# A change to a kernel

A Trainium2 kernel in Tile. Each change is traced through the code before it is run; then its result is given, and at the end why.

## The inputs

From the reference program:

~~~python
D_MODEL = 2048
BATCH = 1
SEQ = 256
DEPTH = 2
DEC_BATCH = 8
DEC_SEQ = 4
PAST_LEN = 2048
PAGE_SIZE = 128
S5_WIDTH = D_MODEL // 2
CONV_WIDTH = D_MODEL - S5_WIDTH
S5_GROUP_CH = 16
S5_GROUPS = S5_WIDTH // S5_GROUP_CH
S5_STATE = 64
IN_COLS = S5_WIDTH + 2 * CONV_WIDTH
CONV_K = 31
D_FF = (11 * D_MODEL) // 4
FFN_K = 3
PE_DIM = 256
LN_EPS = 1e-5
DT_MIN = 1e-3
DT_MAX = 1e-1
ALPHA = (2.0 * DEPTH) ** 0.25
BETA = (8.0 * DEPTH) ** -0.25
kernel_name = "hymba_s5_conformer_convffn_deepnorm_step"
~~~

The reference program's inputs, by name, type and shape:

~~~text
x_prompt: float32 [1, 256, 2048]
x_sample: float32 [8, 4, 2048]
state_s5_re: float32 [2, 8, 64, 64]
state_s5_im: float32 [2, 8, 64, 64]
cache_conv: float32 [2, 8, 30, 1024]
cache_ffn_conv: float32 [2, 8, 2, 11264]
p_prompt: float32 [2, 1, 256, 256]
p_sample: float32 [2, 8, 4, 256]
w_in: float32 [2, 2048, 3072]
s5_lam_re: float32 [2, 64, 64]
s5_lam_im: float32 [2, 64, 64]
s5_log_dt: float32 [2, 64]
s5_b_re: float32 [2, 64, 64, 16]
s5_b_im: float32 [2, 64, 64, 16]
s5_c_re: float32 [2, 64, 16, 64]
s5_c_im: float32 [2, 64, 16, 64]
s5_d: float32 [2, 64, 16]
s5_w_glu: float32 [2, 1024, 1024]
conv_w: float32 [2, 31, 1024]
conv_b: float32 [2, 1024]
conv_ln_g: float32 [2, 1024]
conv_ln_b: float32 [2, 1024]
w_out: float32 [2, 2048, 2048]
ln1_g: float32 [2, 2048]
ln1_b: float32 [2, 2048]
ffn_w_up: float32 [2, 2048, 11264]
ffn_conv_w: float32 [2, 3, 11264]
ffn_conv_b: float32 [2, 11264]
ffn_w_down: float32 [2, 5632, 2048]
ln2_g: float32 [2, 2048]
ln2_b: float32 [2, 2048]
pe_w: float32 [2, 256, 2048]
pe_w_gate: float32 [2, 2048, 2048]
ln3_g: float32 [2, 2048]
ln3_b: float32 [2, 2048]
~~~

## The kernel

This version passes the check below. Parts that the changes do not touch are left out, as marked.

~~~python
from contextlib import ExitStack
import concourse.bass as bass
import concourse.tile as tile
from concourse import mybir
from concourse.masks import make_identity
F32 = mybir.dt.float32
F32R = mybir.dt.float32r
I32 = mybir.dt.int32
AF = mybir.ActivationFunctionType
OP = mybir.AluOpType
P = 128
DM = 2048
KD = DM // P
SEQ = 256
NB = 8
NT = 4
TOK = SEQ + NB * NT
DEPTH = 2
GROUPS = 64
ST = 64
CIN = 16
NPAIR = GROUPS // 2
S5C = 8
CVC = 8
CK = 31
FF = 44
FH = (15, 15, 14)
PEK = 2
EPS = 1e-5
ALPHA = (2.0 * DEPTH) ** 0.25
CW = 30 + SEQ + 1
CS = CK - 1 + NT + 1
CBW = CW + NB * CS
STW = CBW - 3
EW = 2 + SEQ + NB * 6
TG = TOK // 3
STEP = 4
NCH = TOK // STEP
UB = 8
SB = 8
SPLIT_AHEAD = 2
RAW_BUFS = 4
SUB_BUFS = 5
LO_BUFS = 4
RATE = (1.05, 0.9)
SETUP_RATE = 3
BANK = 1400.0
TICK = 2
U_LAG = 8000.0
BACK_LAG = 7000.0
LOAD_LAG = 8000.0
PS_LAG = 1500.0
PJ_LAG = 6000.0
Q_LAG = 3000.0
W1 = 8
MEAN = 4
B_LAG = 6000.0
M0_LAG = 8000.0
L0_LAG = 4000.0
LOOK = 1
EV_GAP = 10
NATIVE = 10
U_AT = {1: [4], 2: [5], 5: [6]}
U_END = 7
V_CUT = (6, 9)
PRM = {}
_o = 0
for _n, _w in (("ln1_g", 16), ("ln1_b", 16), ("ln2_g", 16), ("ln2_b", 16),
               ("conv_b", 8), ("conv_ln_g", 8), ("conv_ln_b", 8), ("s5_d", 8),
               ("ffn_conv_w0", 88), ("ffn_conv_w1", 88), ("ffn_conv_w2", 88), ("ffn_conv_b", 88)):
    PRM[_n] = _o
    _o += _w
NPRM = _o
NMIX = PRM["ffn_conv_w0"]
EPARTS = ((0, 1), (2, 3, 4, 5), (6, 7), (8, 9), (10, 11, 12, 13), (14, 15))
def _order(mat, ms, ks, g):
    ms, ks = list(ms), list(ks)
    out = [(mat, k, m) for k in ks for m in ms[:g]]
    for m in ms[g:]:
        out += [(mat, k, m) for k in ks]
    return out
def layer_phases():
    ph = [("u0", _order("w_in", range(4), range(KD), 4))]
    for j in range(CVC):
        ph.append((f"p{j}", _order("w_in", [8 + j, 16 + j], range(KD), 0)))
        if j in U_AT:
            ph.append((f"v{j}", _order("w_in", U_AT[j], range(KD), 0)))
    ph.append(("vz", _order("w_in", [U_END], range(KD), 0)))
    ph.append(("oc", _order("w_out", range(KD), range(8, KD), 5)))
    ph.append(("g", _order("s5_w_glu", range(8), range(8), 4)))
    ph.append(("os", _order("w_out", range(KD), range(8), 5)))
    for z, ms in enumerate(EPARTS[:3]):
        ph.append((f"e{z}", _order("pe_w", ms, range(PEK), 0)))
    j0 = 0
    for h, n in enumerate(FH):
        ms = [m for j in range(j0, j0 + n) for m in (j, FF + j)]
        ph.append((f"up{h}", _order("ffn_w_up", ms, range(KD), 5 if h == 0 else 0)))
        ks = list(range(j0, j0 + n))
        dn = [("ffn_w_down", k, m) for m in (0, 1) for k in ks[:-2]]
        dn += [("ffn_w_down", k, m) for m in (0, 1) for k in ks[-2:]]
        dn += _order("ffn_w_down", range(2, KD), ks, 0)
        ph.append((f"dn{h}", dn))
        j0 += n
    for z, ms in enumerate(EPARTS[3:]):
        ph.append((f"e{3 + z}", _order("pe_w", ms, range(PEK), 0)))
    ph.append(("pg", _order("pe_w_gate", range(KD), range(KD), 5)))
    return ph
PHASES = layer_phases()
NBLK = sum(len(b) for _, b in PHASES)
NUNIT = NBLK // UB
assert NUNIT * UB == NBLK
class Meter:
    def __init__(self, core, eng):
        self.core, self.eng = core, eng
    def __getattr__(self, name):
        f = getattr(self.eng, name)
        def call(out, *args, **kw):
            n = 1
            for d in out.shape[1:]:
                n *= d
            self.core.dve_t += 70.0 + n / 0.96
            return f(out, *args, **kw)
        return call
class Pair:
    def __init__(self, *t):
        self.t = t
    def __getitem__(self, ix):
        return self.t[ix[1]]
class Core:
    def __init__(self, tc, a, ctx):
        self.tc, self.nc, self.a, self.ctx = tc, tc.nc, a, ctx
        self.V = Meter(self, tc.nc.vector)
        self.pe_t = self.pe_l = self.dve_t = 0.0
        self.scan = None
        self.rate = SETUP_RATE
        self.bg = []
        self.late, self.timed = [], []
        self.evq, self.ev_pos, self.acc_n = [], 0, 0
        self.lz, self.lz_n = None, 0
        self.pos = 0
        self.next_dma = 0
        self.next_hi = 0
        self.next_lo = 0
        self.raw = {}
        self.sub = {}
        self.nblk = DEPTH * NBLK
    def stream_dma(self, upto):
        upto = min(upto, self.nblk // UB - 1)
        while self.next_dma <= upto:
            u = self.next_dma
            t = self.wp.tile([P, UB * P], F32, tag="wraw", name="wraw", bufs=RAW_BUFS)
            self.nc.sync.dma_start(t, self.a["wts"][u])
            self.raw[u] = t
            self.next_dma += 1
    def stream_hi(self, upto):
        upto = min(upto, self.nblk // SB - 1)
        while self.next_hi <= upto:
# ... lines 158 to 165 left out
            hi = self.wp.tile([P, SB * P], F32R, tag="whi", name="whi", bufs=SUB_BUFS)
# ... lines 167 to 169 left out
    def stream_lo(self, upto):
        upto = min(upto, self.nblk // SB - 1)
        while self.next_lo <= upto:
# ... lines 173 to 177 left out
            lo = self.wp.tile([P, SB * P], F32R, tag="wlo", name="wlo", bufs=LO_BUFS)
            self.V.tensor_tensor(lo, self.raw.pop(s), self.sub[s][0].bitcast(F32), OP.subtract)
            self.sub[s].append(lo)
            self.next_lo += 1
            self.stream_dma(s + RAW_BUFS)
    def next_block(self):
        s, o = divmod(self.pos, SB)
        if o == 0:
            ahead = min(SPLIT_AHEAD, s)
# ... lines 187 to 189 left out
        if o % TICK == 0:
            if s < NATIVE:
                self.need(2 * s + o // 4)
            self.tick()
        self.pos += 1
        return [w[:, o * P:(o + 1) * P] for w in self.sub[s]]
    def start(self, gen, rate):
        b = [gen, rate, 0.0]
        self.bg.append(b)
        return b
    def defer(self, n, fn):
        self.late.append([n, fn])
    def at(self, ns, fn):
        self.timed.append((self.pe_t + ns, fn))
    def run_timed(self, force=False):
        for x in list(self.timed):
            if force or x[0] <= self.pe_t:
                self.timed.remove(x)
                x[1]()
    def flush(self):
        while self.late:
            self.late.pop(0)[1]()
    def tick(self):
        for x in self.late:
            x[0] -= 1
        while self.late and self.late[0][0] <= 0:
            self.late.pop(0)[1]()
        self.run_timed()
        if self.scan:
            self.scan[2] = min(self.scan[2] + self.rate * (self.pe_t - self.pe_l), BANK)
            while self.scan and self.scan[2] > 0 and self.step(self.scan):
                pass
        self.pe_l = self.pe_t
        for b in list(self.bg):
            if b is self.scan:
                continue
            b[2] = min(b[2] + b[1], 2 * b[1])
            while b[2] > 0 and self.step(b):
                pass
    def step(self, b):
# ... lines 230 to 232 left out
        except StopIteration:
            if b in self.bg:
                self.bg.remove(b)
            if b is self.scan:
                self.scan = None
            return False
        if cost is None:
            return False
        b[2] -= self.dve_t - t if b is self.scan else cost
        return True
    def finish(self, b):
        while b in self.bg:
            self.step(b)
            self.run_timed(True)
    def among(self, gens):
        while gens:
            for g in list(gens):
                try:
                    x = next(g)
                except StopIteration:
                    gens.remove(g)
                    break
                if x is not None:
                    yield x
                    break
            else:
                yield None
    def pipeline(self, n, stages):
        last = max(d for d, _ in stages)
        for t in range(n + last):
            for d, f in stages:
                if 0 <= t - d < n:
                    f(t - d)
            if t >= last:
                yield
    def lazy(self, gen):
        self.lz, self.lz_n = gen, 0
    def need(self, k):
        while self.lz is not None and self.lz_n <= k + LOOK:
            try:
                next(self.lz)
                self.lz_n += 1
            except StopIteration:
                self.lz = None
    def acc_tile(self):
        while self.evq and self.evq[0][0] <= self.acc_n - 5:
            self.evict()
        self.acc_n += 1
        return self.ps.tile([P, 512], F32, tag="acc", name="acc", bufs=5)
    def evict(self):
        self.evq.pop(0)[1]()
        self.ev_pos = self.pos
    def sums(self, blocks):
        tot = {}
        for _, k, m in blocks:
            tot[m] = tot.get(m, 0) + 1
        return tot, {m: 0 for m in tot}, {}
    def run(self, blocks, xs, evac, sums=None, wide=False):
        nc = self.nc
        tot, seen, accs = sums or self.sums(blocks)
        k0, pend = blocks[0][1], []
        for _, k, m in blocks:
            if pend and k != k0:
                for out, w, xl in pend:
                    nc.tensor.matmul(out, w, xl, start=False, stop=False)
                pend = []
            w = self.next_block()
            if m not in accs:
                if wide and len(accs) == 4:
                    accs[m] = (1 << 30, self.ps.tile([P, 512], F32, tag="one", name="acc5", bufs=1))
                else:
                    t = self.acc_tile()
                    accs[m] = (self.acc_n, t)
            out = accs[m][1][:, :TOK]
            n = seen[m]
            first, last = n == 0, n == tot[m] - 1
            if len(w) == 1:
                self.pe_t += 485.0
                nc.tensor.matmul(out, w[0], self.x32[k], start=first, stop=last)
            else:
                xh, xl = xs(k)
                self.pe_t += 400.0
                nc.tensor.matmul(out, w[0], xh, start=first, stop=False)
                if k == k0 and not last and (pend or not seen[m]):
                    nc.tensor.matmul(out, w[1], xh, start=False, stop=False)
                    pend.append((out, w[0], xl))
                else:
                    nc.tensor.matmul(out, w[0], xl, start=False, stop=False)
                    nc.tensor.matmul(out, w[1], xh, start=False, stop=last)
            seen[m] += 1
            if last:
                a, t = accs.pop(m)
                self.evq.append((a, lambda m=m, t=t: evac(m, t[:, :TOK])))
            if self.evq and self.pos - self.ev_pos >= EV_GAP:
                self.evict()
        while self.evq:
            self.evict()
    def strips(self, out, w, x, start, stop):
        for b in range(4):
            c = slice(32 * b, 32 * b + 32)
            self.nc.tensor.matmul(out[c], w[:, c], x, start=start, stop=stop, tile_position=(0, 32 * b))
    def ln_begin(self, n):
        return {"n": n, "i": 0}
    def ln_tile(self, tag, bufs=1):
        return self.lp.tile([P, TOK], F32, tag=tag, name=tag, bufs=bufs)
    def ln_banks(self, st, n):
        if st["n"] != DM:
            return [self.acc_tile() for _ in range(n)]
        t = self.ps.tile([P, 2, 512], F32, tag="two", name="lnp", bufs=1)
        return [t[:, i] for i in range(n)]
    def ln_acc(self, st, v, last=False):
        nc = self.nc
        i = st["i"]
        st["i"] += 1
        if i == 0:
            def mean():
                cps = self.ln_banks(st, 1)[0]
                nc.tensor.matmul(cps[:, :TOK], self.ones_1, v, start=True, stop=True)
                st["c"], st["s1"], st["s2"] = self.ln_tile("ln_c"), self.ln_tile("ln_s1"), self.ln_tile("ln_s2")
                nc.scalar.activation(st["c"], cps[:, :TOK], AF.Copy, scale=1.0 / P)
                st["v0"] = v
            def first():
                self.V.tensor_tensor(v, v, st["c"], OP.subtract)
                nc.scalar.activation(st["s2"], v, AF.Square)
            self.defer(st.get("mean", 2) if st["n"] == DM else MEAN, mean)
            self.defer(2, first)
            return
        def shift():
            if not (last and st.get("pre")):
                self.V.tensor_tensor(v, v, st["c"], OP.subtract)
            st["q"] = self.ln_tile("ln_q", 1)
            nc.scalar.activation(st["q"], v, AF.Square)
        def add():
            if last:
                st["tail"] = (v, st["q"])
                return
            self.V.tensor_tensor(st["s1"], st["v0"] if i == 1 else st["s1"], v, OP.add)
            self.V.tensor_tensor(st["s2"], st["s2"], st["q"], OP.add)
        self.defer(1, shift)
        self.defer(2, add)
    def ln_pre(self, st, v, scale=1.0):
        def pre():
            st["pre"] = True
            self.V.scalar_tensor_tensor(v, v, scale, st["c"], op0=OP.mult, op1=OP.subtract)
        self.defer(3, pre)
    def ln_finish(self, st, fill=None, keep=False, subs=()):
        nc = self.nc
        fill = fill or (lambda i: None)
        V = self.V
        full, col = self.ones_d, self.ones_d[:, 0:1]
# ... lines 383 to 387 left out
        def stats(k, i, v):
            for z in range(3):
                nc.tensor.matmul(b0[:TG, 3 * i + z:3 * i + z + 1], v[:, TG * z:TG * z + TG], col,
                                 start=(k + i + z == 0), stop=(k + i + z == 4))
        stats(0, 0, st["s1"])
        stats(0, 1, st["s2"])
        nc.tensor.matmul(b1[:, :TOK], full, st["s1"], start=True, stop=False)
        fill(0)
        stats(1, 0, tail[0])
        nc.tensor.matmul(b1[:, :TOK], full, tail[0], start=False, stop=True)
        stats(1, 1, tail[1])
        q, t, w = [self.lp.tile([TG, 3], F32, tag=f"ln_n{k}", name=f"ln_n{k}", bufs=1) for k in range(3)]
        e = self.lp.tile([TG, 6], F32, tag="ln_ne", name="ln_ne", bufs=1)
        yi = self.lp.tile([TG, 3], I32, tag="ln_ni", name="ln_ni", bufs=1)
        subs = list(subs)
        def sub(n=1):
            while subs and n:
                subs.pop(0)()
                n -= 1
# ... lines 407 to 434 left out
        dg = self.lp.tile([TG, 3, TG], F32, tag="ln_dg", name="ln_dg", bufs=1)
# ... lines 436 to 439 left out
        nc.tensor.matmul(b0[:, 8:8 + TOK], self.ones_1[:TG], dg.rearrange("p z t -> p (z t)"),
                         start=True, stop=True)
        if keep:
            for k, n in (("md", "ln_s1"), ("r", "ln_s2")):
# ... lines 444 to 446 left out
    def ln_sub(self, st, v):
        nc = self.nc
        self.V.tensor_tensor(v, v, st["md"], OP.subtract)
    def ln_scale(self, st, v):
        t = self.ln_tile("ln_d", 2)
        self.V.tensor_tensor(t, v, st["r"], OP.mult)
        return t
    def split_hi(self, k, src, scale=1.0):
        self.nc.scalar.activation(self.xh[k], src, AF.Copy, scale=scale)
    def split_lo(self, k, src, scale=1.0):
        if scale == 1.0:
            self.V.tensor_tensor(self.xl[k], src, self.xh[k].bitcast(F32), OP.subtract)
        else:
            self.V.scalar_tensor_tensor(self.xl[k], src, scale, self.xh[k].bitcast(F32),
                                                op0=OP.mult, op1=OP.subtract)
    def split_x(self, k, src, scale=1.0):
        self.split_hi(k, src, scale)
        self.split_lo(k, src, scale)
    def xs(self, k):
        self.need(k)
        return self.xh[k], self.xl[k]
    def prm(self, name, i):
        if name in ("ln3_g", "ln3_b"):
            return self.ln3[:, self.layer, int(name == "ln3_b"), i:i + 1]
        o = PRM[name] + i
        if o >= NMIX:
            return self.parf[:, o - NMIX:o - NMIX + 1]
        return self.par[:, o:o + 1]
    def ln_layer(self, st, which, fill=None):
        nc = self.nc
        early = 2 if which == 3 else 2
        self.ln_finish(st, fill, subs=[lambda m=m: self.ln_sub(st, self.x32[m]) for m in range(early)])
        gb = [(self.prm(f"ln{which}_g", m), self.prm(f"ln{which}_b", m)) for m in range(KD)]
        def norm(m):
            t = self.ln_scale(st, self.x32[m])
            g, b = gb[m]
            nc.scalar.activation(self.xh[m], t, AF.Identity, bias=b, scale=g)
            nc.scalar.activation(self.x32[m], t, AF.Identity, bias=b, scale=g)
        def low(m):
            self.V.tensor_tensor(self.xl[m], self.x32[m], self.xh[m].bitcast(F32), OP.subtract)
        self.lazy(self.pipeline(KD, ((2, norm), (3, low), (0, lambda m: m < early or self.ln_sub(st, self.x32[m])))))
        self.need(-LOOK)
        if fill:
            fill(2)
    def setup(self, mp):
        nc, a = self.nc, self.a
        C = DEPTH * NPAIR
        V = self.V
# ... lines 495 to 497 left out
        def tl(w=C):
            k = -(-w // C)
            while used[0] + k > room[0][1]:
                room.pop(0)
                used[0] = 0
            o = used[0] * C
            used[0] += k
            return room[0][0][:, o:o + w]
# ... lines 506 to 508 left out
        MG = 12582912.0
        def exp_parts(x, y, n, r, acc, si):
            V.tensor_scalar(y, x, -87.0, 88.0, op0=OP.max, op1=OP.min)
            V.tensor_scalar(n, y, 1.4426950408889634, MG, op0=OP.mult, op1=OP.add)
            V.tensor_scalar(n, n, -MG, None, op0=OP.add)
            V.scalar_tensor_tensor(r, n, -0.693145751953125, y, op0=OP.mult, op1=OP.add)
            V.scalar_tensor_tensor(r, n, -1.4286068203094172e-06, r, op0=OP.mult, op1=OP.add)
            V.tensor_scalar(acc, r, 1.0 / 40320.0, None, op0=OP.mult)
            for f in (5040.0, 720.0, 120.0, 24.0, 6.0, 2.0, 1.0):
                V.scalar_tensor_tensor(acc, acc, 1.0 / f, r, op0=OP.add, op1=OP.mult)
            V.tensor_scalar(si.bitcast(I32), n, 127.0, 8388608.0, op0=OP.add, op1=OP.mult)
            return acc, si
# ... lines 521 to 529 left out
        thr = mp.tile([P, C], F32R, tag="yw", name="thr", bufs=1)
# ... lines 531 to 585 left out
        def cmul(o, x, y, n):
            w = [u[:, :n] for u in u1]
            y = [v.rearrange("p (k c) -> p k c", k=1).to_broadcast([P, n, C]) for v in y]
            V.tensor_tensor(w[0], x[0], y[0], OP.mult)
            V.tensor_tensor(w[1], x[1], y[1], OP.mult)
            V.tensor_tensor(o[0], w[0], w[1], OP.subtract)
            V.tensor_tensor(w[0], x[0], y[1], OP.mult)
            V.tensor_tensor(w[1], x[1], y[0], OP.mult)
            V.tensor_tensor(o[1], w[0], w[1], OP.add)
# ... lines 595 to 602 left out
        tp = self.ps.tile([P, 512], F32, tag="one", name="tp", bufs=1)
        for s in range(4):
            for i in range(2):
                for g in range(2):
                    h = slice(g * ST, (g + 1) * ST)
                    lhs = self.q[h, i] if s == 3 else qs[i][h, 2 - s]
                    o = (2 * s + i) * ST
                    nc.tensor.matmul(tp[h, o:o + ST], lhs, self.ident[h, h], start=True, stop=True,
                                     tile_position=(g * ST, g * ST))
        self.pe_t += 1700.0
# ... lines 613 to 617 left out
    def wait(self, ns):
        t = self.pe_t + ns
        for _ in range(40):
            if self.pe_t >= t:
                return
            yield None
    def until(self, t):
        yield from self.wait(t - self.pe_t)
    def stack_tile(self, mp):
        return mp.tile([P, 4, STW], F32, tag="stack", name="stack", bufs=1)
    def s5(self, l, mp):
        nc, a = self.nc, self.a
        V, G = self.V, nc.gpsimd
        N4 = 4 * NCH
        def once(n, shp):
            return mp.tile(shp, F32, name=n, tag=n, bufs=1)
# ... lines 634 to 641 left out
        H = once("hin", [P, 2, 4, NCH])
# ... lines 643 to 647 left out
        def cols(c):
            return slice(l * NPAIR + 4 * c, l * NPAIR + 4 * c + 4)
        def work(shp):
            while finals:
                finals.pop(0)()
            n = 1
            for d in shp[1:]:
                n *= d
            t = mp.tile([P, 2 * N4], F32, tag="sw", name="sw", bufs=4)[:, :n]
            if len(shp) == 3:
                return t.rearrange("p (a b) -> p a b", b=shp[2])
            return t.rearrange("p (a b c) -> p a b c", b=shp[2], c=shp[3])
        def initial():
            hw = mp.tile([P, NPAIR, NB], F32, name="hw", tag="yw")
            shp = [P, NPAIR, NB]
            sl = slice(l * NPAIR, (l + 1) * NPAIR)
            ar, ai = [self.aP[:, i, 3, sl].rearrange("p (c o) -> p c o", o=1).to_broadcast(shp) for i in range(2)]
            fr, fi = fin[:, :, 0, 1:], fin[:, :, 1, 1:]
            G.tensor_tensor(fr, h0[:, :, 0], ar, OP.mult)
            G.tensor_tensor(hw, h0[:, :, 1], ai, OP.mult)
            G.tensor_tensor(fr, fr, hw, OP.subtract)
            G.tensor_tensor(fi, h0[:, :, 1], ar, OP.mult)
            G.tensor_tensor(hw, h0[:, :, 0], ai, OP.mult)
            G.tensor_tensor(fi, fi, hw, OP.add)
        def load_b(c, eng):
            bt = mp.tile([P, 4, 2, ST], F32, name="sbt", tag="sbt", bufs=1)
            eng.dma_start(bt, a["s5b"][l, c])
            return bt
        def load_e(c, eng, bt=None):
            bt = bt or load_b(c, eng)
            qb = mp.tile([P, 4, 2, ST], F32, name="sqb", tag="sqb", bufs=1)
            for q in range(4):
                w = self.qd[l * NPAIR + 4 * c + q].rearrange("s g w -> (s g) w")
                src = bass.AP(tensor=w.tensor, offset=w.offset, ap=[[P, 8], [0, CIN], [1, P]])
                eng.dma_start(qb[:, q].rearrange("p i s -> p (i s)"), src)
            return bt, qb
        def load_o(c, eng):
            cc = mp.tile([P, 4, 2, CIN], F32, name="scc", tag="scc", bufs=1)
            eng.dma_start(cc, a["s5c"][l][:, 4 * c:4 * c + 4])
            bc = mp.tile([P, 4, 2, CIN], F32, name="sbc", tag="sbc", bufs=1)
            eng.dma_start(bc, a["s5bs"][l][:, 4 * c:4 * c + 4])
            return cc, bc
        def load_u(c):
            us = mp.tile([P, 4, NCH], F32, name="ust", tag="ust", bufs=2)
            d = self.u_d[c][0].rearrange("(q c) s n -> c q s n", q=4)
            for s in range(4):
                nc.sync.dma_start(us[32 * s:32 * s + 32], d[:, :, s])
            return us
# ... lines 696 to 708 left out
        def make_o(c, cc, bc):
# ... lines 710 to 736 left out
            while state["y"]:
                yield None
            state["k"] = True
            kps = self.ps.tile([P, 512], F32, tag="one", name="kps", bufs=1)
            self.pe_t += 400.0
# ... lines 742 to 747 left out
            for g in range(2):
                nc.scalar.activation(kp[:, 3:7, g], kv, AF.Copy, scale=self.mask2[:, g:g + 1])
            self.at(PS_LAG + 500.0, lambda: state.update(k=False))
            yield None
            k0 = kp[:, 3].rearrange("p g o -> p (g o)")
            V.scalar_tensor_tensor(k0, self.eye, self.prm("s5_d", c), k0, op0=OP.mult, op1=OP.add)
            kd = self.dp.tile([P, 7 * 2 * CIN], F32, tag="k_d", name="k_d", bufs=2)
# ... lines 755 to 763 left out
            def back():
                for s in range(4):
                    nc.sync.dma_start(tm[32 * s:32 * s + 32], kw[:, :, (3 - s) * 32:(3 - s) * 32 + P])
                self.at(LOAD_LAG, lambda: state.update(o=c))
            self.at(BACK_LAG, back)
        def tables(c):
            tb = mp.tile([P, 2, N4], I32, tag="stb", name="stb", bufs=1)
# ... lines 771 to 780 left out
            f = tb.bitcast(F32)
            self.at(2500.0, lambda: nc.scalar.activation(f, tb, AF.Sin, scale=6.283185307179586 / 4294967296.0))
            return f
        def inject(us):
            v = self.ps.tile([P, 2, 512], F32, tag="two", name="bu", bufs=1)
            self.pe_t += 1000.0
            for q in range(4):
                for i in range(2):
                    self.strips(v[:, i, q * NCH:(q + 1) * NCH], em[:, q, i], us[:, q], True, True)
            return v
        def scan(c, v, tb):
            shp = [P, 2, N4]
            cosb, sinb = [tb[:, k:k + 1].to_broadcast(shp) for k in range(2)]
            A, B = work(shp), work(shp)
# ... lines 795 to 816 left out
            def final():
                f = fin[:, 4 * c:4 * c + 4]
                G.tensor_tensor(f[:, :, 0, 0:1], Bv[:, 0, :, e - 1:e], Av[:, 1, :, e - 1:e], OP.subtract)
                G.tensor_tensor(f[:, :, 1, 0:1], Av[:, 0, :, e - 1:e], Bv[:, 1, :, e - 1:e], OP.add)
                for i in range(2):
                    G.tensor_tensor(f[:, :, i, 1:], f[:, :, i, 1:], Bv[:, i, :, e:], OP.add)
            finals.append(final)
        def project(c, us):
            y = self.ps.tile([P, 512], F32, tag="one", name="y", bufs=1)
            self.pe_t += 1500.0
            for q in range(4):
                o = y[:, q * NCH:(q + 1) * NCH]
                self.strips(o, tm[:, q], us[:, q], True, False)
                self.strips(o, om[:, q, 0], H[:, 0, q], False, False)
                self.strips(o, om[:, q, 1], H[:, 1, q], False, True)
            return y
        def gelu(c, y):
            y5 = mp.tile([P, N4], F32, tag="y5", name="y5", bufs=1)
            w = mp.tile([P, N4], F32, tag="yw", name="yw", bufs=1)
            nc.scalar.activation(w, y[:, :N4], AF.Square)
            nc.scalar.activation(y5, y[:, :N4], AF.Copy)
            self.at(PS_LAG + 1000.0, lambda: state.update(y=False))
            nc.scalar.activation(w, w, AF.Identity, bias=1.0, scale=0.044715)
            yield from self.wait(1500.0)
# ... lines 841 to 844 left out
            d = self.dp.tile([P, 4, NCH], F32, tag="y_d", name="y_d", bufs=2)
# ... lines 846 to 848 left out
            def back():
                for q in range(4):
                    nc.sync.dma_start(u[32 * q:32 * q + 32], dv[:, :, q])
                self.gdone.append((c, self.pe_t + LOAD_LAG))
            self.at(BACK_LAG, back)
        state = {"i": -1, "p": -1, "e": -1, "o": -1, "y": False, "k": False}
        finals = []
        def prep():
            if l == 0:
                yield from self.wait(Q_LAG)
            while l and not self.u_d:
                yield None
            ge = load_e(0, nc.gpsimd, bt0)
            yield from self.wait(L0_LAG if l == 0 else LOAD_LAG)
            go = go0
            for c in range(S5C):
# ... lines 865 to 868 left out
                if c + 1 < S5C:
                    self.at(B_LAG, lambda: nxt.append(load_e(c + 1, nc.sync)))
                yield from make_o(c, *go)
                if c + 1 < S5C:
# ... lines 873 to 895 left out
        def loads():
            for c in range(S5C):
                while c not in self.u_d or state["p"] < c - 2:
                    yield None
                yield from self.until(self.u_d[c][1])
                us[c] = load_u(c)
                self.at(LOAD_LAG, lambda c=c: ready.add(c))
        def tail(c, us):
            yield from self.wait(PJ_LAG)
            while finals:
                finals.pop(0)()
            while state["o"] < c or state["k"]:
                yield None
            state["y"] = True
            y = project(c, us)
            state["p"] = c
            yield from self.wait(PS_LAG)
            yield from gelu(c, y)
# ... lines 914 to 925 left out
    def mixer(self, l, ph):
        nc, a = self.nc, self.a
        V = self.V
        with self.tc.tile_pool(name="mx", bufs=1) as mp:
            self.u32 = [mp.tile([P, TOK], F32, name=f"u32_{c}", tag=f"u32_{c}") for c in range(S5C)]
            cvo = [mp.tile([P, TOK], F32, name=f"cvo_{c}", tag=f"cvo_{c}") for c in range(CVC)]
            self.u_d, self.gdone = {}, []
            scan = self.scan = self.start(self.s5(l, mp), 0.0)
            def ev_u(m, acc):
                t = self.u32[m].rearrange("p (s n) -> p s n", s=STEP)
                nc.scalar.activation(t, acc.rearrange("p (n s) -> p s n", s=STEP), AF.Copy)
                d = self.dp.tile([P, STEP, NCH], F32, tag=f"u_d{m}", name=f"u_d{m}", bufs=1)
                nc.gpsimd.dma_start(d, t)
                self.u_d[m] = (d, self.pe_t + U_LAG)
            self.run(ph["u0"], self.xs, ev_u)
            cst = self.ln_begin(CVC * P)
            stacks, cbuf = {}, {}
            def stack(j):
                cb, d = cbuf.pop(j)
                cw = mp.tile([P, 4, 8, 32], F32, tag="cw", name="cw", bufs=1)
                nc.gpsimd.dma_start(cw, a["convw"][l, j])
                out = self.stack_tile(mp)
                def back(eng):
                    for s in range(4):
                        eng.dma_start(out[32 * s:32 * s + 32], d[:, s:s + STW].rearrange("(b c) w -> c b w", b=4))
                back(nc.gpsimd if j < CVC - 1 else nc.sync)
                nc.gpsimd.dma_start(a["convo"][l, j], cb)
                stacks[j] = (out, cw)
            def window(t, b, off):
                w = t[:, b, off:off + (NB - 1) * CS + NT]
                return bass.AP(tensor=w.tensor, offset=w.offset, ap=[list(w.ap[0]), [CS, NB], [1, NT]])
            gsplit = set()
            def split_g(force=False, n=S5C):
                while n and self.gdone and (force or self.gdone[0][1] <= self.pe_t):
                    c = self.gdone.pop(0)[0]
                    self.split_x(c, self.u32[c])
                    gsplit.add(c)
                    n -= 1
            def conv(j):
                st, cw = stacks.pop(j)
                o = self.acc_tile()
                for k in range(8):
                    self.tick()
                    self.pe_t += 500.0
                    for b in range(4):
                        nc.tensor.matmul(o[32 * b:32 * b + 32, :SEQ], cw[:, b, k], st[:, b, 4 * k:4 * k + SEQ],
                                         start=(k == 0), stop=False, tile_position=(0, 32 * b))
                    for b in range(4):
                        nc.tensor.matmul(o[32 * b:32 * b + 32, SEQ:TOK], cw[:, b, k], window(st, b, CW + 4 * k),
                                         start=False, stop=(k == 7), tile_position=(0, 32 * b))
                nc.scalar.activation(cvo[j], o[:, :TOK], AF.Identity, bias=self.prm("conv_b", j))
                self.ln_acc(cst, cvo[j], j == CVC - 1)
            for j in range(CVC):
                cb = mp.tile([P, CBW], F32, tag="cbuf", name="cbuf", bufs=1)
                nc.gpsimd.dma_start(cb, a["convi"][l, j])
                d = self.dp.tile([P, CBW], F32, tag="cb_d", name="cb_d", bufs=2)
                cbuf[j] = (cb, d)
                part = {}
                def ev(m, acc):
                    t = mp.tile([P, TOK], F32, tag="cvt", name="cvt", bufs=3)
                    if m < 16:
                        nc.scalar.activation(t, acc, AF.Copy, scale=0.5)
                        part["v"] = t
                        return
                    nc.scalar.activation(t, acc, AF.Tanh, scale=0.5)
                    v = part["v"]
                    def glu():
                        V.scalar_tensor_tensor(cb[:, 30:30 + SEQ], t[:, :SEQ], 1.0, v[:, :SEQ],
                                               op0=OP.add, op1=OP.mult)
                        new = cb[:, CW:].rearrange("p (b t) -> p b t", t=CS)[:, :, CK - 1:CK - 1 + NT]
                        V.scalar_tensor_tensor(new, t[:, SEQ:].rearrange("p (b t) -> p b t", t=NT), 1.0,
                                               v[:, SEQ:].rearrange("p (b t) -> p b t", t=NT),
                                               op0=OP.add, op1=OP.mult)
                        nc.gpsimd.dma_start(d, cb)
                        part["done"] = True
                    self.defer(2, glu)
                self.run(ph[f"p{j}"], self.xs, ev)
                if j:
                    conv(j - 1)
                while "done" not in part:
                    self.late.pop(0)[1]()
                stack(j)
                if j in U_AT:
                    self.run(ph[f"v{j}"], self.xs, ev_u)
            vz = ph["vz"]
            vsum = self.sums(vz)
            self.run(vz[:V_CUT[0]], self.xs, ev_u, vsum)
            conv(CVC - 1)
            self.run(vz[V_CUT[0]:V_CUT[1]], self.xs, ev_u, vsum)
            self.flush()
            self.ln_finish(cst, lambda z: z and self.run(vz[V_CUT[1]:], self.xs, ev_u, vsum), keep=True)
            th = {}
            def c_norm(j):
                t = self.ln_scale(cst, cvo[j])
                nc.scalar.activation(cvo[j], t, AF.Identity, bias=self.prm("conv_ln_b", j),
                                     scale=self.prm("conv_ln_g", j))
                nc.scalar.activation(t, cvo[j], AF.Tanh, scale=0.5)
                th[j] = t
            def c_silu(j):
                V.scalar_tensor_tensor(cvo[j], th.pop(j), 1.0, cvo[j], op0=OP.add, op1=OP.mult)
                self.split_hi(8 + j, cvo[j], 0.5)
            self.lazy(self.pipeline(CVC, ((0, lambda j: self.ln_sub(cst, cvo[j])), (1, c_norm), (2, c_silu),
                                          (3, lambda j: self.split_lo(8 + j, cvo[j], 0.5)))))
            def xs_c(k):
                self.need(k - 8)
                return self.xh[k], self.xl[k]
            def ev_c(m, acc):
                V.scalar_tensor_tensor(self.x32[m], self.x32[m], ALPHA, acc, op0=OP.mult, op1=OP.add)
            self.run(ph["oc"], xs_c, ev_c, wide=True)
            def xs_g(k):
                split_g()
                while k not in gsplit:
                    self.step(scan)
                    self.run_timed(True)
                    split_g(True)
                return self.xh[k], self.xl[k]
            def ev_g(m, acc):
                t = mp.tile([P, TOK], F32, tag="cvt", name="gt", bufs=3)
                nc.scalar.activation(t, acc, AF.Tanh, scale=0.25)
                w = mp.tile([P, TOK], F32, tag="cvt", name="gt", bufs=3)
                V.scalar_tensor_tensor(w.rearrange("p (n s) -> p s n", s=STEP),
                                       t.rearrange("p (s n) -> p s n", s=STEP), 1.0,
                                       self.u32[m].rearrange("p (s n) -> p s n", s=STEP), op0=OP.add, op1=OP.mult)
                self.split_x(8 + m, w, 0.25)
            self.run(ph["g"], xs_g, ev_g)
            self.finish(scan)
            self.load_p(l, mp)
            st = self.ln_begin(DM)
            def ev_s(m, acc):
                V.tensor_tensor(self.x32[m], self.x32[m], acc, OP.add)
                self.ln_acc(st, self.x32[m], m == KD - 1)
                if m == 6:
                    self.ln_pre(st, self.x32[KD - 1])
            self.run(ph["os"], lambda k: (self.xh[8 + k], self.xl[8 + k]), ev_s, wide=True)
        return st
    def load_p(self, l, mp):
        nc = self.nc
        self.phi = self.pp.tile([P, PEK, TOK], F32R, name="phi", tag="phi", bufs=1)
        self.plo = self.pp.tile([P, PEK, TOK], F32R, name="plo", tag="plo", bufs=1)
        p32 = mp.tile([P, PEK, TOK], F32, name="p32", tag="sw", bufs=4)
        nc.sync.dma_start(p32, self.a["pt"][l])
        nc.scalar.activation(self.phi, p32, AF.Copy)
        self.V.tensor_tensor(self.plo, p32, self.phi.bitcast(F32), OP.subtract)
    def embed_part(self, ph, z, e):
        self.run(ph[f"e{z}"], lambda k: (self.phi[:, k], self.plo[:, k]),
                 lambda m, acc: self.nc.scalar.activation(e[m % 8], acc, AF.Copy, scale=0.5))
    def ffn(self, l, ph, st, e8):
        nc, a = self.nc, self.a
        V = self.V
        with self.tc.tile_pool(name="ff", bufs=1) as fp:
            self.parf = fp.tile([P, NPRM - NMIX], F32, name="parf", tag="parf")
            nc.sync.dma_start(self.parf, a["prm"][l][:, NMIX:])
            NH = 2 * max(FH)
            ring = [fp.tile([P, EW], F32, name=f"fe{i}", tag=f"fe{i}") for i in range(3)]
            for t in ring:
                nc.gpsimd.memset(t[:, 0:2], 0.0)
            nh = max(FH)
            hh = [fp.tile([P, TOK], F32R, name=f"hh{i}", tag=f"hh{i}") for i in range(nh)]
            hl = [fp.tile([P, TOK], F32R, name=f"hl{i}", tag=f"hl{i}") for i in range(nh)]
            cnt = [0]
            half = {}
            def samp(t, o, n):
                return t[:, o:o + NB * 6].rearrange("p (b x) -> p b x", x=6)[:, :, :n]
            def ev_up(m, acc):
                e = ring[cnt[0] % 3]
                cnt[0] += 1
                j = m % FF
                z = 2 * (j - j0) + m // FF
                es = e[:, 2 + SEQ:].rearrange("p (b x) -> p b x", x=6)
                nc.gpsimd.tensor_copy(es[:, :, 0:2], cache[:, z])
                nc.scalar.activation(e[:, 2:2 + SEQ], acc[:, :SEQ], AF.Copy)
                nc.scalar.activation(es[:, :, 2:6], acc[:, SEQ:].rearrange("p (b t) -> p b t", t=NT), AF.Copy)
                o = fp.tile([P, EW], F32, tag="fo", name="fo", bufs=3)
                w = EW - 2
                nc.scalar.activation(o[:, :w], e[:, 2:EW], AF.Identity,
                                     bias=self.prm("ffn_conv_b", m), scale=self.prm("ffn_conv_w2", m))
                V.scalar_tensor_tensor(o[:, :w], e[:, 1:EW - 1], self.prm("ffn_conv_w1", m), o[:, :w],
                                       op0=OP.mult, op1=OP.add)
                V.scalar_tensor_tensor(o[:, :w], e[:, 0:EW - 2], self.prm("ffn_conv_w0", m), o[:, :w],
                                       op0=OP.mult, op1=OP.add)
                nc.gpsimd.tensor_copy(stage[:, z, :, 0], e[:, SEQ:EW:6])
                nc.gpsimd.tensor_copy(stage[:, z, :, 1], e[:, SEQ + 1:EW:6])
                if m < FF:
                    half[j] = o
                    return
                g = half.pop(j)
                th = fp.tile([P, EW], F32, tag="fth", name="fth", bufs=3)
                nc.scalar.activation(th[:, :w], g[:, :w], AF.Tanh, scale=0.5)
                V.scalar_tensor_tensor(g[:, :w], th[:, :w], 1.0, g[:, :w], op0=OP.add, op1=OP.mult)
# ... lines 1115 to 1120 left out
                V.scalar_tensor_tensor(hl[i], h, 0.5, hh[i].bitcast(F32), op0=OP.mult, op1=OP.subtract)
            self.ln_layer(st, 1, lambda z: self.embed_part(ph, z, e8))
            st = self.ln_begin(DM)
            def ev_d0(m, acc):
                V.scalar_tensor_tensor(self.x32[m], self.x32[m], ALPHA, acc, op0=OP.mult, op1=OP.add)
            def ev_dn(m, acc):
                V.tensor_tensor(self.x32[m], self.x32[m], acc, OP.add)
                if last:
                    self.ln_acc(st, self.x32[m], m == KD - 1)
                    if m == 6:
                        self.ln_pre(st, self.x32[KD - 1])
            j0 = 0
            for h, n in enumerate(FH):
                last = h == len(FH) - 1
                cache = fp.tile([P, NH, NB, 2], F32, name="fcache", tag="fcache")
                nc.sync.dma_start(cache[:, :2 * n], a["ffni"][l][:, j0:j0 + n].rearrange("p j g b t -> p (j g) b t"))
                stage = fp.tile([P, NH, 9, 2], F32, name="fstage", tag="fstage")
                self.run(ph[f"up{h}"], self.xs, ev_up, wide=True)
                nc.gpsimd.dma_start(a["ffno"][l][:, j0:j0 + n].rearrange("p j g b t -> p (j g) b t"), stage[:, :2 * n])
                self.run(ph[f"dn{h}"], lambda k: (hh[k - j0], hl[k - j0]), ev_d0 if h == 0 else ev_dn)
                j0 += n
        return st
    def samp4(self, t):
        w = t[:, SEQ + 2:SEQ + 2 + (NB - 1) * 6 + NT]
        return bass.AP(tensor=w.tensor, offset=w.offset, ap=[list(w.ap[0]), [6, NB], [1, NT]])
    def embed(self, l, ph, st, e8):
        nc, a = self.nc, self.a
        V = self.V
        with self.tc.tile_pool(name="pg", bufs=1) as ep:
            e = e8 + [ep.tile([P, TOK], F32, name=f"e{m}", tag=f"e{m}") for m in range(8, KD)]
            self.ln_layer(st, 2, lambda z: self.embed_part(ph, 3 + z, e[8:]))
            st3 = self.ln_begin(DM)
            st3["mean"] = 4
            def ev(m, acc):
                t = ep.tile([P, TOK], F32, tag="et", name="et", bufs=2)
                nc.scalar.activation(t, acc, AF.Tanh, scale=0.5)
                V.scalar_tensor_tensor(t, t, 1.0, e[m], op0=OP.add, op1=OP.mult)
                V.scalar_tensor_tensor(self.x32[m], self.x32[m], 1.0 if m == KD - 1 else ALPHA, t,
                                       op0=OP.mult, op1=OP.add)
                self.ln_acc(st3, self.x32[m], m == KD - 1)
                if m == 6:
                    self.ln_pre(st3, self.x32[KD - 1], ALPHA)
            self.run(ph["pg"], self.xs, ev, wide=True)
        if l + 1 < DEPTH:
            self.ln_layer(st3, 3)
            return
        early = 0
        self.ln_finish(st3, subs=[lambda m=m: self.ln_sub(st3, self.x32[m]) for m in range(early)])
        def out(m):
            t = self.ln_scale(st3, self.x32[m])
            nc.scalar.activation(self.x32[m], t, AF.Identity, bias=self.prm("ln3_b", m), scale=self.prm("ln3_g", m))
            nc.sync.dma_start(a["y"][m], self.x32[m])
        for _ in self.pipeline(KD, ((0, lambda m: m < early or self.ln_sub(st3, self.x32[m])), (1, out))):
            pass
    def build(self):
        nc, tc, a = self.nc, self.tc, self.a
        ctx = self.ctx
        self.pp = ctx.enter_context(tc.tile_pool(name="pp", bufs=1))
        self.wp = ctx.enter_context(tc.tile_pool(name="wp", bufs=1))
        self.lp = ctx.enter_context(tc.tile_pool(name="lp", bufs=1))
        self.ps = ctx.enter_context(tc.tile_pool(name="ps", bufs=1, space=bass.MemoryType.PSUM))
        self.dp = ctx.enter_context(tc.tile_pool(name="dp", bufs=1, space=bass.MemoryType.DRAM))
        pp = self.pp
        self.x32 = [pp.tile([P, TOK], F32, name=f"x32_{k}") for k in range(KD)]
        self.xh = [pp.tile([P, TOK], F32R, name=f"xh_{k}") for k in range(KD)]
        self.xl = [pp.tile([P, TOK], F32R, name=f"xl_{k}") for k in range(KD)]
        self.ones_d = pp.tile([P, P], F32, name="ones_d")
        self.ones_1 = pp.tile([P, P], F32, name="ones_1")
        self.ident = pp.tile([P, P], F32, name="ident")
        self.quart = pp.tile([P, 1], I32, name="quart")
        self.tix = pp.tile([P, NCH], I32, name="tix")
        self.keep = pp.tile([P, NCH], F32, name="keep")
        self.eye = pp.tile([P, 32], F32, name="eye")
        for k in range(KD):
            nc.sync.dma_start(self.x32[k], a["xt"][k])
            if k % 2 and k < 2 * RAW_BUFS:
                self.stream_dma(k // 2)
        nc.vector.memset(self.ones_d, 1.0 / DM)
        nc.vector.memset(self.ones_1, 1.0)
        warm = self.lp.tile([P, 1], F32, tag="warm", name="warm", bufs=1)
# ... lines 1201 to 1209 left out
        for k in (64, 96):
            nc.gpsimd.tensor_tensor(self.eye, self.eye, self.ident[:, k:k + 32], OP.add)
        self.lazy(self.pipeline(KD, ((0, lambda k: self.split_hi(k, self.x32[k])),
                                     (1, lambda k: self.split_lo(k, self.x32[k])))))
        self.ln3 = pp.tile([P, DEPTH, 2, KD], F32, name="ln3")
        nc.sync.dma_start(self.ln3, a["ln3"])
        self.mask2 = pp.tile([P, 2], F32, name="mask2")
        nc.sync.dma_start(self.mask2, a["mask2"])
        C = DEPTH * NPAIR
        self.mag = pp.tile([P, C], F32, name="mag")
        self.aP = pp.tile([P, 2, 4, C], F32, name="aP")
        self.q = pp.tile([P, 2, C], F32, name="q")
        self.fint = pp.tile([P, C], I32, name="fint")
        self.qd = self.dp.tile([C, STEP, 2, P], F32, name="q_d")
        ph = dict(PHASES)
        for l in range(DEPTH):
            self.layer = l
            self.par = pp.tile([P, NMIX], F32, name="par", tag="par", bufs=1)
            nc.sync.dma_start(self.par, a["prm"][l][:, :NMIX])
            st = self.mixer(l, ph)
            with tc.tile_pool(name="e8", bufs=1) as ep:
                e8 = [ep.tile([P, TOK], F32, name=f"e{m}", tag=f"e{m}") for m in range(8)]
                st = self.ffn(l, ph, st, e8)
                self.embed(l, ph, st, e8)
        assert self.pos == self.nblk
def hybrid_kernel(tc, a):
    with tc.manual_schedule(), ExitStack() as ctx:
        Core(tc, a, ctx).build()
def _pack(inp):
# ... lines 1239 to 1251 left out
    o["wts"] = wts.reshape(DEPTH * NUNIT, P, UB * P)
    def feat(xp, xs):
        x = np.concatenate([xp.reshape(SEQ, -1), xs.reshape(NB * NT, -1)], 0)
        return np.ascontiguousarray(x.T)
    o["xt"] = feat(f["x_prompt"], f["x_sample"]).reshape(KD, P, TOK)
    o["pt"] = np.stack([feat(f["p_prompt"][l], f["p_sample"][l]).reshape(PEK, P, TOK).transpose(1, 0, 2)
                        for l in range(DEPTH)])
    prm = np.zeros((DEPTH, P, NPRM), np.float32)
    for l in range(DEPTH):
        def put(name, v):
            v = v.reshape(-1, P).T
            prm[l, :, PRM[name]:PRM[name] + v.shape[1]] = v
# ... lines 1264 to 1268 left out
    o["prm"] = prm
    o["ln3"] = np.stack([f[n].reshape(DEPTH, KD, P) for n in ("ln3_g", "ln3_b")], 1).transpose(3, 0, 1, 2)
    def st(v):
        return v.reshape(DEPTH, NPAIR, 2, ST).transpose(2, 3, 0, 1).reshape(P, DEPTH * NPAIR)
# ... lines 1273 to 1277 left out
    def by_state(names, order):
        v = np.stack([f[n].transpose(order).reshape(DEPTH, NPAIR, 2, ST, CIN) for n in names], 2)
        return v.transpose(0, 3, 4, 1, 2, 5).reshape(DEPTH, P, NPAIR, 2, CIN)
# ... lines 1281 to 1302 left out
OUTS = {
    "y": (KD, P, TOK),
    "fin": (DEPTH, P, NPAIR, 2, 9),
    "convo": (DEPTH, CVC, P, CBW),
# ... lines 1307 to 1322 left out
def kernel(**inputs):
    import concourse.bacc as _bacc
    from concourse.bass_utils import run_bass_kernel_spmd as _run
    nc = _bacc.Bacc("TRN2", target_bir_lowering=False, num_devices=1)
    packed = _pack(inputs)
    arrays, a = {}, {}
    for name, v in packed.items():
        arrays[f"in_{name}_dram"] = v
        a[name] = nc.dram_tensor(f"in_{name}_dram", v.shape, F32, kind="ExternalInput").ap()
    for i, (name, shape) in enumerate(OUTS.items()):
        a[name] = nc.dram_tensor(f"out_{i}_dram", shape, F32, kind="ExternalOutput").ap()
# ... lines 1334 to 1338 left out
~~~

## The check

Each version is built for the chip and then run in the instruction-level simulator with its race detector on. The run must end, and the outputs must be finite and agree with the reference within bounds. A version can fail by a data race, a semaphore race, a deadlock, NaN or inf, wrong values, a read of memory that it has not written, or a refusal by the build. The simulator fills memory that was never written with NaN and refuses most reads of bytes that still belong to an earlier tile. Tile gives a tile its slot at its first write; tiles of one tag take their slots in the order in which the code first writes them, while other ready work may be reordered; a deadlock over slots is found when the kernel is built.

## Change 1, to the kernel above

~~~diff
--- before.py
+++ after.py
@@ -59,10 +59,11 @@
 L0_LAG = 4000.0
 LOOK = 1
 EV_GAP = 10
+HALF_GAP = 6
 NATIVE = 10
-U_AT = {1: [4], 2: [5], 5: [6]}
+U_AT = {0: [4], 2: [5], 7: [6]}
 U_END = 7
-V_CUT = (6, 9)
+V_CUT = (0, 4)
 PRM = {}
 _o = 0
 for _n, _w in (("ln1_g", 16), ("ln1_b", 16), ("ln2_g", 16), ("ln2_b", 16),
@@ -287,7 +288,7 @@
         for _, k, m in blocks:
             tot[m] = tot.get(m, 0) + 1
         return tot, {m: 0 for m in tot}, {}
-    def run(self, blocks, xs, evac, sums=None, wide=False):
+    def run(self, blocks, xs, evac, sums=None, wide=False, gap=EV_GAP):
         nc = self.nc
         tot, seen, accs = sums or self.sums(blocks)
         k0, pend = blocks[0][1], []
@@ -323,7 +324,7 @@
             if last:
                 a, t = accs.pop(m)
                 self.evq.append((a, lambda m=m, t=t: evac(m, t[:, :TOK])))
-            if self.evq and self.pos - self.ev_pos >= EV_GAP:
+            if self.evq and self.pos - self.ev_pos >= gap:
                 self.evict()
         while self.evq:
             self.evict()
@@ -1009,7 +1010,6 @@
                     self.run(ph[f"v{j}"], self.xs, ev_u)
             vz = ph["vz"]
             vsum = self.sums(vz)
-            self.run(vz[:V_CUT[0]], self.xs, ev_u, vsum)
             conv(CVC - 1)
             self.run(vz[V_CUT[0]:V_CUT[1]], self.xs, ev_u, vsum)
             self.flush()
@@ -1031,7 +1031,7 @@
                 return self.xh[k], self.xl[k]
             def ev_c(m, acc):
                 V.scalar_tensor_tensor(self.x32[m], self.x32[m], ALPHA, acc, op0=OP.mult, op1=OP.add)
-            self.run(ph["oc"], xs_c, ev_c, wide=True)
+            self.run(ph["oc"], xs_c, ev_c, wide=True, gap=HALF_GAP)
             def xs_g(k):
                 split_g()
                 while k not in gsplit:
@@ -1056,7 +1056,7 @@
                 self.ln_acc(st, self.x32[m], m == KD - 1)
                 if m == 6:
                     self.ln_pre(st, self.x32[KD - 1])
-            self.run(ph["os"], lambda k: (self.xh[8 + k], self.xl[8 + k]), ev_s, wide=True)
+            self.run(ph["os"], lambda k: (self.xh[8 + k], self.xl[8 + k]), ev_s, wide=True, gap=HALF_GAP)
         return st
     def load_p(self, l, mp):
         nc = self.nc
~~~

### Trace

1. The diff in order.
- `HALF_GAP = 6` is a new constant.
- `U_AT` becomes `{0: [4], 2: [5], 7: [6]}`. It moves the w_in blocks of u4 and u6, and so the moments at which `self.u_d[4]` and `self.u_d[6]` appear.
- `V_CUT` becomes `(0, 4)`, which changes the slices of `vz`, whose sum sits in one `acc` bank.
- `run` gains `gap`, which sets the pace of evictions.
- The first partial `run` of `vz` is removed.
- `oc` and `os` use gap 6. Both are wide, so they use four `acc` banks plus one `one` bank.

2. Does the weight stream still match its consumption? `layer_phases` appends `v{j}` after `p{j}` for each j in `U_AT`, and `mixer` runs `ph[f"v{j}"]` after `stack(j)` for the same keys. The new order is u0, p0, v0, p1, p2, v2, ..., p7, v7, vz. Columns 4, 5, 6 and 7 each occur once. Three v phases of 16 blocks remain, so NBLK is unchanged and the UB assertion holds. `PHASES` also sits above the point where packing would read it, though part of `_pack` is left out.

3. The `vz` slices. `vz` has 16 blocks, k=0..15, m=7. An empty `vz[:0]` would fail on `blocks[0][1]`, but that call is gone. `vz[0:4]` starts with k0=0. Block 0 issues `start=True` with w[0] and xh, then w[1] with xh, and pends w[0] with xl. Block k=1 sees `k != k0` and issues the pended product. Seen is 4 at the end. The last slice holds k=4..15. At k=4, `pend` is empty and `seen[m]` is 4, so nothing is pended and all three products are issued. k=15 has n=15, so `last` is true. The slices cover 0..15 exactly.

4. Is a pended product lost when a slice ends? Only k=0 pends, and the same slice reaches k=1. This closes at the line `if pend and k != k0`.

5. Banks for `vz` and the conv LayerNorm. `conv(7)` now takes its `acc` tile before u7 has one. u7 takes the next, and `ln_banks(st, n)` takes further `acc` tiles because `st["n"]` is 1024. If u7 has number A, the LayerNorm tiles are A+1 and A+2, assuming the two names b0 and b1 printed in use. The slot of A returns at A+5. u7 finishes inside `fill`, part of which is left out, so no slot cycle shows here.

6. Deferred work. `conv(0)` defers `mean` by 4 and `first` by 2. They formerly ran in v1 and now run in p2. `late` is popped from the front, so `mean` runs before `first`, and both come before the `shift` of `conv(1)`. `mean` takes one `acc` tile between those of m=10 and m=18, with none held for long. `flush()` still stands before `ln_finish`, so `st["tail"]` is set.

7. `stack(7)` and `conv(7)`. `stack(7)` follows `conv(6)`, so the single `stack` slot has had its last reader issued. v7 then issues 16 blocks, and `conv(7)` reads the tile through a dependency that Tile tracks. The removed run was only filler.

8. `gap` and the accumulators. Does an earlier eviction read an unfinished sum? An entry joins `evq` only at `last`, after `stop`. For `oc`, `ev_c` scales `x32[m]` once, whichever gap is used. For `os`, evictions stay in list order, so the `m == KD - 1` order is kept. `ln_pre` at m=6 defers three ticks and still follows `mean`, deferred at m=0 or by pop order. No fault here.

9. The late u6. The `one` tag has a single buffer. It is used by `kps`, by `y` in `project`, and by `acc5` of a wide run. Can `y` be first written while `acc5` is open? `oc` opens five sums over k=8..15. Block 5 takes `acc5`, its last matmul comes at block 40, and its eviction comes later. `evq` is FIFO: m0 leaves near block 36, then one leaves per 6 blocks, so m4 leaves near block 60. At 400 ns a block, `acc5` holds `one` from about 2000 to 24000 ns of `oc`.

10. When does `project(6)` fall? `ev_u` sets `self.pe_t + U_LAG`, which is +8000. `load_u` follows, `LOAD_LAG` adds 8000, and `PJ_LAG` in `tail` adds 6000. That makes 22000 ns after v7, plus the vector work of `scan`. A whole-group operand has 2*4*72 = 576 columns, so it costs about 670 ns by `Meter`. About a dozen such operations, part of them left out, bring the total near 30000. `wait` gives up after 40 polls, which can only shorten this.

11. When does `oc` begin after v7? `conv(7)` adds 4000 and `vz` adds 6400. `oc` therefore starts near 10400 plus a little, and on v7's clock the `acc5` window runs from about 12500 to 35000. `project(6)` near 30000 lands inside it. Before the change, u6 came after v5. p6, p7, three convs and vz lay between, more than 40000 ns, so `project(6)` was finished before `oc`.

12. Is there a guard? `tail` runs the pending finals, waits on `state["o"]` and `state["k"]`, then sets `state["y"]` and calls `project`. `run` sets no state when it takes `acc5`, and `accs` is local. Lines 873 to 895 and 914 to 925 are left out, so the exact start of `tail` is not seen.

13. What follows an overlap? The first strip of `y` needs the `one` slot, which frees only after `ev_c` has read `acc5`. That read needs `acc5` matmuls, or a vector eviction, which the code issues after `y`. The kernel is written under `tc.manual_schedule()`, so the tensor engine's instructions keep the order written, and the later matmuls cannot pass the strip. This is a slot cycle. If the overlap falls after block 40, the eviction is still later in the written order than `y`, which is the same cycle for a slot given in order.

14. Does group 7 run into the same window? It follows vz by at least 22000 ns plus its scan, and the release is now near 24000, so it most likely clears it. Group 6 is the exposed one.

15. Weighing. Stream order, the split sum, deferral order and eviction all hold. The one serious finding is the delayed group 6, whose `y` competes with the long-lived `acc5` for one bank. It depends on timing constants and on partly hidden scan costs, so it is likely rather than certain. A longer scan would push `project(6)` past the release, and the version would then pass. The forecast is a slot deadlock found at the build.

Verdict before the run: it deadlocks (chance of passing: 46 in 100).

### Result

The version deadlocked.

~~~text
DeadlockException: Deadlock detected!
Tile kps_3900 (needed by I-3901, InstMatmult from kernel.py::745) is waiting for a slot of tag 'one' of pool 'ps' (bufs=1); all of that tag's slots are held by acc5_3608.
Tile wraw_3957 (needed by I-3958, InstDMACopy from kernel.py::153) is waiting for a slot of tag 'wraw' (without tag= or offset=, a tile's tag is its name) of pool 'wp' (bufs=4); all of that tag's slots are held by wraw_3716, wraw_3781, wraw_3822, wraw_3897.
If the tiles on a line above must be live at the same time, raise bufs= for their tag or give some of them another tag.
  line 1334, in kernel: with tile.TileContext(nc) as tc:
~~~

## Trying a fix

`kps_3900`, written in `make_o`, waits for the only `one` buffer, which `acc5_3608` holds; the `wraw` line names the weight stream stalled at four buffers. Step 9 named this bank, but steps 10 to 14 expected `y` of group 6. Only `oc` runs wide while the scan lives: `finish(scan)` precedes `os`, `up0` and `pg`. Its fifth sum opens at block 5 and ends at block 40, so a `kps` issued between precedes `acc5` matmuls on the tensor queue. Moving u6 from v5 to v7 likely set it off, by delaying the later tables. `state` orders only `kps` against `y`. A repair must keep scan and `oc` off one bank. Dropping `wide` in `oc` does so and keeps the new schedule: five open sums fit five `acc` buffers.

~~~diff
--- before.py
+++ after.py
@@ -1032,5 +1032,5 @@
             def ev_c(m, acc):
                 V.scalar_tensor_tensor(self.x32[m], self.x32[m], ALPHA, acc, op0=OP.mult, op1=OP.add)
-            self.run(ph["oc"], xs_c, ev_c, wide=True, gap=HALF_GAP)
+            self.run(ph["oc"], xs_c, ev_c, gap=HALF_GAP)
             def xs_g(k):
                 split_g()
~~~

No wide sum is then open while the scan runs, so `kps` and `y` share `one` only with each other. In `oc` the first sum is evicted at block 36, before block 41 opens the sixth tile; further evictions every 6 blocks stay ahead of a new tile every 8. The fourth and fifth sums reuse the LayerNorm banks, whose `keep=True` copies are likely issued before. That left-out part and later scan work inside `g` are the remaining risks. Chance of passing: 82 in 100.

The patched version passed the check.

The run confirms that taking `oc` off tag `one` cures the fault for the check; which group's `kps` collided and the `U_AT` trigger stay guesses that rest on left-out lines, and the patched version was not run on a chip. The fifth sum now takes the fifth `acc` buffer, so none is spare while the five sums are open. "only with each other" is false: `tp` in `setup` also uses `tag="one"`. "must keep" is too strong: a guard could also serve.

## Why change 1 failed

The rule, from the code and the message: when every buffer of a tag is held, the next tile waits for an old tile's last use, which, where `tc.manual_schedule()` keeps each engine's instructions in the order written, as here, must not be queued behind work that needs the new tile. Tag `one` has a single buffer, so one open `acc5` is enough. The passing kernel also runs `oc` wide. Its old placement in `U_AT` and `V_CUT` likely kept the background's uses of that bank outside the window; no guard did, since `run` reads no `state`.

On a chip. The build stops while the instructions are being ordered, so no program exists and nothing reaches a chip.

The trace in hindsight. The forecast was right, and steps 9, 12 and 13 decided it: the long-lived `acc5`, no guard in `run`, and its release queued behind the newcomer.

Step 15's "whose `y` competes with the long-lived `acc5`" does not match the run: the waiting tile is `kps`. Step 9 listed `kps`, but steps 10 to 14 timed only `project`. Its list of users of tag `one` also leaves out `tp` in `setup`. The end of step 13 is too strong: after block 40 the cycle also needs something between the new tile and the eviction that waits for the new tile, which the printed lines do not establish. Step 15's statement that a longer scan would make the version pass does not follow, since moving `project(6)` alone does not keep `kps` out of the window.

The recounted figures hold: 576 columns, 10400 ns for `conv(7)` plus `vz`, and the eviction of m=4 near block 60. The scan total near 30000 ns and the clearance in step 14 rested on left-out lines and estimates. The failing run settles that an overlap occurs. The pass of the patched version bears out that it is cured with the new `U_AT` and `V_CUT` left in place. Which group's `kps` it was stays open.

To carry over. When a change moves foreground phases against a background generator, list the tiles of each tag that both sides use, count how many can be live against its buffers, and where they can exceed them look for a guard in the code, since timing constants alone do not keep their lifetimes apart.
